# A change to a kernel

A Trainium2 kernel in Tile. Each change is traced through the code before it is run; then its result is given, and at the end why.

## The inputs

From the reference program:

~~~python
D_MODEL = 1024
BATCH = 1
SEQ = 512
DEPTH = 1
N_META = 16
D_FF = 2816
EPS = 1e-6
FOURIER_GROUPS = 8
FOURIER_GROUP_DIM = 64
D_FOURIER = FOURIER_GROUPS * FOURIER_GROUP_DIM
D_SCONV = 512
SCONV_WIDTH = 3
DN_HEADS = 4
DN_HEAD_DIM = 128
D_DN = DN_HEADS * DN_HEAD_DIM
DN_CONV_WIDTH = 3
CHUNK = 64
N_BRANCH = 3
PROJ_SIZES = (D_FOURIER, 3 * D_SCONV, 3 * D_DN, D_DN, 2 * DN_HEADS, 2 * DN_HEADS, N_BRANCH * D_MODEL)
D_IN_PROJ = D_FOURIER + 3 * D_SCONV + 3 * D_DN + D_DN + 4 * DN_HEADS + N_BRANCH * D_MODEL
kernel_name = "hybrid_fourier_shortconv_gdn_encoder"
_drawn_inputs = setup_inputs
def setup_inputs(seed: int = 0) -> dict:
    key = jax.random.key(seed)
    ks = jax.random.split(key, 20)
    f32 = jnp.float32
    def dense(k, shape, fan_in):
        return jax.random.normal(k, shape, f32) * fan_in ** -0.5
    x = jax.random.normal(ks[0], (BATCH, SEQ, D_MODEL), f32)
    meta_tokens = jax.random.normal(ks[1], (N_META, D_MODEL), f32)
    norm_gains = 1.0 + 0.05 * jax.random.normal(ks[2], (DEPTH, 6, D_MODEL), f32)
    ffn1_wi = dense(ks[3], (DEPTH, D_MODEL, 2 * D_FF), D_MODEL)
    ffn1_wo = dense(ks[4], (DEPTH, D_FF, D_MODEL), D_FF)
    ffn2_wi = dense(ks[5], (DEPTH, D_MODEL, 2 * D_FF), D_MODEL)
    ffn2_wo = dense(ks[6], (DEPTH, D_FF, D_MODEL), D_FF)
    w_in = dense(ks[7], (DEPTH, D_MODEL, D_IN_PROJ), D_MODEL)
    sconv_w = dense(ks[8], (DEPTH, SCONV_WIDTH, D_SCONV), SCONV_WIDTH)
    dn_conv_w = dense(ks[9], (DEPTH, DN_CONV_WIDTH, 3 * D_DN), DN_CONV_WIDTH)
    dn_A_log = jnp.log(jax.random.uniform(ks[10], (DEPTH, 2, DN_HEADS), f32, 1.0, 16.0))
    dt = jnp.exp(jax.random.uniform(ks[11], (DEPTH, 2, DN_HEADS), f32,
                                    math.log(1e-3), math.log(1e-1)))
    dn_dt_bias = dt + jnp.log(-jnp.expm1(-dt))
    dn_norm = 1.0 + 0.05 * jax.random.normal(ks[12], (DEPTH, DN_HEAD_DIM), f32)
    w_fourier = dense(ks[13], (DEPTH, D_FOURIER, D_MODEL), D_FOURIER)
    w_sconv_out = dense(ks[14], (DEPTH, D_SCONV, D_MODEL), D_SCONV)
    w_dn_out = dense(ks[15], (DEPTH, D_DN, D_MODEL), D_DN)
    w_out = dense(ks[16], (DEPTH, D_MODEL, D_MODEL), D_MODEL)
    return {"x": x, "meta_tokens": meta_tokens, "norm_gains": norm_gains,
            "ffn1_wi": ffn1_wi, "ffn1_wo": ffn1_wo, "ffn2_wi": ffn2_wi, "ffn2_wo": ffn2_wo,
            "w_in": w_in, "sconv_w": sconv_w, "dn_conv_w": dn_conv_w, "dn_A_log": dn_A_log,
            "dn_dt_bias": dn_dt_bias, "dn_norm": dn_norm, "w_fourier": w_fourier,
            "w_sconv_out": w_sconv_out, "w_dn_out": w_dn_out, "w_out": w_out}
def setup_inputs(seed=0):
    import zlib
    import numpy as np
    out = dict(_drawn_inputs(seed))
    spreads = {}
    factors = {'dn_norm': 3.975}
    for name, (base, spread) in spreads.items():
        noise = np.random.default_rng([zlib.crc32(name.encode()), seed]).standard_normal(out[name].shape)
        drawn = base * np.exp(spread * noise) if base else spread * noise
        out[name] = __import__('jax').numpy.asarray(drawn.astype(out[name].dtype))
    for name, factor in factors.items():
        out[name] = (out[name] * factor).astype(out[name].dtype)
    return out
~~~

## The kernel

This version passes the check below. Parts that the changes do not touch are left out, as marked.

~~~python
import math
from contextlib import ExitStack
import numpy as np
import concourse.bass as bass
import concourse.tile as tile
from concourse import bass_utils, mybir
F32 = mybir.dt.float32
F32R = mybir.dt.float32r
I32 = mybir.dt.int32
AF = mybir.ActivationFunctionType
ALU = mybir.AluOpType
PSUM = bass.MemoryType.PSUM
DRAM = bass.MemoryType.DRAM
P = 128
NM = 16
S = 512
L = S + NM
D = 1024
FF = 2816
KD = D // P
KF = FF // P
HN = L // 2
NH = 4
EPS = 1e-6
# ... lines 25 to 31 stand in the diff
AB = 3.0
KB = 5
SB0 = 4
SB1 = 5
FIN = 10.0
FV = 4.0
KN = 13.0
SC = 1.8
# ... lines 40 to 47 left out
NFOLD = L // 2 + 1
# ... lines 49 to 57 left out
def constants():
    c = np.zeros((P, NCONST), np.float32)
    def put(n, a):
        o, w = _C[n]
        c[:, o:o + w] = a
    i = np.arange(P)
    same = (i[:, None] // 64) == (i[None, :] // 64)
    put("triF", same & (i[:, None] <= i[None, :]))
    put("triB", same & (i[:, None] >= i[None, :]))
    put("bones", same)
    put("sel0", (i[:, None] < 64) & np.ones((1, P), bool))
    put("sel1", (i[:, None] >= 64) & np.ones((1, P), bool))
    q = np.arange(64)
    put("i64", (i[:, None] % 64) == q[None, :])
    put("mF", np.where((i[:, None] % 64) <= q[None, :], 0.0, -1e30))
    put("mB", np.where((i[:, None] % 64) >= q[None, :], 0.0, -1e30))
    put("mrow", (i < NM)[:, None])
    put("epsc", np.full((P, 1), EPS))
    ang = 2 * np.pi * (np.outer(q, q) % 64) / 64
    sc = 1.0 / math.sqrt(L * 64)
    for n, f in (("c64", np.cos(ang)), ("s64", np.sin(ang))):
# ... lines 79 to 81 left out
        put(n, b)
    n = np.arange(3 * P)
    k = np.arange(NTAB)
    a2 = 2 * np.pi * (np.outer(n, k) % L) / L
# ... lines 86 to 88 left out
class Cols:
    def __init__(self, a, m, b, joined):
        self.u = slice(a, b)
        self.halves = (slice(a, m), slice(m, b))
        self.joined = joined
ALLC = Cols(0, HN, L, False)
NEAR = Cols(NM - 4, HN + 6, L, False)
REAL = Cols(NM, NM + S // 2, L, True)
class Out:
    def __init__(self, full, half):
        self.full, self.half = full, half
# ... lines 100 to 102 left out
    def matmul(self, out, lhsT, rhs, **kw):
        n = 1
        for d in rhs.shape[1:]:
            n *= d
        m = 1
        for d in lhsT.shape[1:]:
            m *= d
        if rhs.dtype == F32R:
            self.at += max(0.107, n / 2400 + 0.0025)
        else:
            self.at += 4 * max(0.0535 * m / P, n / 2400)
        return self.e.matmul(out, lhsT, rhs, **kw)
    def transpose(self, *a):
        self.at += 0.109
        return self.e.transpose(*a)
class K:
    def __init__(self, tc, A, ctx):
        self.tc, self.nc, self.A = tc, tc.nc, A
        self.n = 0
        self.sides = []
# ... lines 123 to 128 stand in the diff
        self.pb = e(tc.tile_pool(name="pb", bufs=4, space=PSUM))
        self.pd = e(tc.tile_pool(name="pd", bufs=4, space=PSUM))
    def uid(self, s):
        self.n += 1
        return f"{s}_{self.n}"
    def t(self, pool, tag, shape, dt=F32, bufs=None):
        kw = {} if bufs is None else {"bufs": bufs}
        return pool.tile(shape, dt, tag=tag, name=self.uid(tag), **kw)
    def big(self):
        return self.t(self.pb, "pb", [P, 512])
    def dnp(self):
        return self.t(self.pd, "pd", [P, 512])
# ... lines 141 to 143 left out
    def xtile(self, dt=F32R):
        return self.t(self.xp, "x", [P, KD, L], dt, 2)
    def htile(self):
        return self.t(self.xp, "h", [P, KD, L])
    def ytile(self, shape=None, dt=F32):
        return self.t(self.xp, "y", shape or [P, KD, HN], dt, 2)
    def small(self):
        return self.t(self.tp, "s", [P, HN], F32, 2)
    def side(self, gen, wait):
        self.sides.append([self.T.at + wait, gen])
    def tick(self):
        for s in list(self.sides):
            if s[0] <= self.T.at:
                w = next(s[1], None)
                if w is None:
                    self.sides.remove(s)
                else:
                    s[0] = self.T.at + w
    def drain_to(self, name):
        while any(g.__name__ == name for _, g in self.sides):
            self.T.at = max(self.T.at, min(s[0] for s in self.sides))
            self.tick()
    def drain(self):
# ... lines 167 to 178 stand in the diff
        return h, l
    def split(self, h, l, src):
        self.nc.scalar.copy(h, src)
        self.nc.vector.tensor_tensor(l, src, h.bitcast(F32), op=ALU.subtract)
    def mm(self, views, w, x, wk, xk, start, stop):
        (h, l), (xh, xl) = w, x
        for i, (a, b) in enumerate(((h, xh), (h, xl), (l, xh))):
            for p, c in views:
                self.T.matmul(p, a[:, wk], b[:, xk, c], start=start and i == 0, stop=stop and i == 2)
    def outs(self, C, new=None):
        new = new or self.big
        if C.joined:
            b = new()
            w = S // 2
            return Out([(b, C.u)], [(b[:, i * w:(i + 1) * w], C.halves[i]) for i in range(2)])
        v = [(new()[:, :c.stop - c.start], c) for c in C.halves]
        return Out(v, v)
    def unit(self, src, x, C, nk=KD, new=None):
        w, o = self.load(src, nk), self.outs(C, new)
        for k in range(nk):
            if k:
                self.tick()
            self.mm(o.full, w, x, k, k, k == 0, k == nk - 1)
        return o
    def stat(self, parts):
        nc, T = self.nc, self.T
# ... lines 205 to 208 left out
        b = self.dnp()
        for i, (acc, _) in enumerate(parts):
            for j in range(n):
                T.matmul(b[:q, i * n + j:i * n + j + 1], acc[:, j * q:(j + 1) * q], self.ones[:, :1], start=True, stop=True)
# ... lines 213 to 215 left out
        for i, (_, dst) in enumerate(parts):
            b = self.dnp()
# ... lines 218 to 220 left out
            nc.scalar.copy(dst, b[:, :w])
    def root(self, ps, dst):
        self.nc.scalar.activation(dst, ps, AF.Sqrt, bias=self.eps[:ps.shape[0]])
        self.nc.vector.reciprocal(dst, dst)
    def xstat(self, C, hT, rx):
        V, ACT = self.nc.vector, self.nc.scalar
        W = C.halves[0].stop - C.halves[0].start
        parts = []
        for c in C.halves:
            acc = self.t(self.tp, "acc", [P, HN], F32, 2)[:, :W]
            ACT.activation(acc, hT[:, 0, c], AF.Square)
            for k in range(1, KD):
                sq = self.t(self.tp, "sx", [P, HN], F32, 2)[:, :W]
                ACT.activation(sq, hT[:, k, c], AF.Square)
                V.tensor_tensor(acc, acc, sq, op=ALU.add)
            parts.append((acc, rx[:, c]))
        def gen():
            for acc, dst in parts:
                ps = self.dnp()[:, :W]
                self.T.matmul(ps, self.ones, acc, start=True, stop=True)
                self.root(ps, dst)
            yield 0.0
        self.side(gen(), XW)
    def start_y(self, C):
        W = C.halves[0].stop - C.halves[0].start
        y = [self.ytile() for _ in range(2)]
        acc = [self.t(self.tp, "acc", [P, HN], F32, 2)[:, :W] for _ in range(2)]
        return y, acc
    def evict_y(self, ya, m, ps, gain=None, table=KD - 2, more=False):
        y, acc = ya
        ACT, V = self.nc.scalar, self.nc.vector
        for i, p in ps:
            w = acc[i].shape[1]
            if more:
                V.tensor_tensor(y[i][:, m, :w], y[i][:, m, :w], p, op=ALU.add)
                p = y[i][:, m, :w]
            elif gain is None:
                ACT.copy(y[i][:, m, :w], p)
            else:
                ACT.activation(y[i][:, m, :w], p, AF.Copy, scale=self.gains[:, gain, m:m + 1])
            if m == 0:
                ACT.activation(acc[i], p, AF.Square)
            else:
                sq = self.t(self.tp, "sy", [P, HN], F32, 1)[:, :w]
                ACT.activation(sq, p, AF.Square)
                V.tensor_tensor(acc[i], acc[i], sq, op=ALU.add)
            if more and gain is not None:
                ACT.activation(p, p, AF.Copy, scale=self.gains[:, gain, m:m + 1])
        if m == table:
            ACT.activation(self.junk, acc[0][:, :1], AF.Sqrt)
    def part(self, tile, x, c, w, ahead=None):
        m, flat = tile
        p = self.big()[:, :w]
        for i, (wt, a, b) in enumerate(flat):
            if ahead:
                ahead()
            self.mm([(p, c)], wt, x, a, b, i == 0, i == len(flat) - 1)
        return p
    def start(self, xT, gpre, srcs):
        nc, T, C = self.nc, self.T, ALLC
        V, ACT = nc.vector, nc.scalar
        hT = self.htile()
        x = (self.xtile(), self.xtile())
        self.rx = rx = self.t(self.tp, "rx", [P, L])
        ys = [self.ytile() for _ in range(2)]
        ws = [(ys[i // 2][:, :, (i % 2) * P:(i % 2 + 1) * P], self.t(self.wp, "wh", [P, KD, P], F32R),
               self.t(self.wp, "wl", [P, KD, P], F32R)) for i in range(len(srcs))]
        pieces = [slice(0, 1), slice(1, 2), slice(2, 4), slice(4, 6), slice(6, 8)]
        with self.tc.high_priority():
            for n, q in enumerate(pieces):
                nc.sync.dma_start(hT[:, q], xT[:, q])
                nc.sync.dma_start(ws[0][0][:, q], srcs[0][:, q])
                if n == 0:
                    nc.sync.dma_start(self.gains, self.A["gains"])
                for src, (st, _, _) in zip(srcs[1:], ws[1:]):
                    nc.sync.dma_start(st[:, q], src[:, q])
            for q in pieces:
                for i, (st, h, l) in enumerate(ws):
                    ACT.copy(h[:, q], st[:, q])
                    V.tensor_tensor(l[:, q], st[:, q], h[:, q].bitcast(F32), op=ALU.subtract)
                    if i == 0:
                        for k in range(q.start, q.stop):
                            g = self.gains[:, gpre, k:k + 1]
                            ACT.activation(x[0][:, k], hT[:, k], AF.Copy, scale=g)
                            V.scalar_tensor_tensor(x[1][:, k], hT[:, k], g, x[0][:, k].bitcast(F32),
                                                   op0=ALU.mult, op1=ALU.subtract)
        nc.sync.dma_start(self.ident, self.A["ident"])
        warm = self.dnp()
        for _ in range(WARM):
            T.matmul(warm[:, :P], self.ones, self.ones, start=True, stop=True)
        os = [self.outs(C), self.outs(C), self.outs(C, self.dnp)]
        order = [(j, k) for k in range(KB) for j in range(3)] + [(j, k) for j in range(3) for k in range(KB, KD)]
        for j, k in order:
# ... lines 314 to 320 stand in the diff
        r = self.t(self.tp, "r", [P, L])
        x = (self.xtile(), self.xtile())
        self.rx = rx = self.t(self.tp, "rx", [P, L])
        def step(i, k):
            c = C.halves[i]
            t = self.small()[:, :W]
# ... lines 327 to 332 stand in the diff
                                   op0=ALU.mult, op1=ALU.subtract)
        tiles, tx, tc, more = tail()
        for t in tiles:
            self.evict_y(ya, t[0], [(0, self.part(t, tx, tc[0], W))], table=tiles[0][0] - 1, more=more)
        post = [self.stat([(ya[1][i], r[:, C.halves[i]])]) for i in range(2)]
        def early():
            for _ in range(5):
                yield
            next(post[0])
            for _ in range(4):
                yield
            next(post[0], None)
# ... lines 345 to 347 left out
        for t in tiles:
            self.evict_y(ya, t[0], [(1, self.part(t, tx, tc[1], W, lambda: next(e, None)))], table=-1, more=more)
        for k in range(3, KD):
            step(0, k)
        switch()
        ws = [self.load(a) for a in nxt]
        os = [self.outs(C), self.outs(C), self.outs(C, self.dnp)]
        LAG = 2
        for i in range(KD + LAG):
            if i in (SB0, SB1):
                next(post[1], None)
            for j in range(3):
                k = i - (LAG if j == 2 else 0)
                if 0 <= k < KD:
                    self.mm(os[j].half[:1], ws[j], x, k, k, k == 0, k == KD - 1)
        for k in range(KD):
            step(1, k)
            for j in range(3):
                self.mm(os[j].half[1:], ws[j], x, k, k, k == 0, k == KD - 1)
        self.xstat(C, hT, rx)
        return x, os
    def finish(self, hT, ya, tail, out):
        nc, T = self.nc, self.T
        V, ACT = nc.vector, nc.scalar
        W = S // 2
        cA, cB = REAL.halves
        y, acc = ya
        tiles, tx, tc, more = tail()
# ... lines 376 to 378 left out
        r = self.t(self.tp, "r", [P, L])
        rt = self.t(self.tp, "rt", [P, 8])
        two = lambda a: a.rearrange("p k l -> p (k l)")[:, :2 * D].rearrange("p (t f) -> p t f", t=2)
        hB, oB = two(self.xtile(F32)), two(self.xtile(F32))
        ident = self.ident
        yT = []
        for t in tiles:
            self.evict_y(ya, t[0], [(0, self.part(t, tx, tc[0], W))], 5, -1, more)
        bs = []
        def early():
            for _ in range(5):
                yield
            st = self.stat([(acc[0], r[:, cA])])
            next(st)
            for _ in range(4):
                yield
            next(st, None)
            for k in range(KD):
                t = self.small()
                V.tensor_tensor(t[:, :W], y[0][:, k, :W], r[:, cA], op=ALU.mult)
                V.tensor_tensor(hT[:, k, cA], hT[:, k, cA], t[:, :W], op=ALU.add)
                (nc.sync if k % 2 else nc.scalar).dma_start(outA[:, k], hT[:, k, cA])
            for _ in range(2):
                yield
            for t in range(2):
                for f in range(2):
                    b = self.big()
                    for i in range(4):
                        T.transpose(b[:, i * P:(i + 1) * P],
                                    hT[:, 4 * f + i, cB.start + t * P:cB.start + (t + 1) * P], ident)
                        if i % 2:
                            yield
                    ACT.copy(hB[:, t, f * 512:(f + 1) * 512], b)
            bs.extend(self.big() for _ in range(2))
            yT.extend([self.dnp() for _ in range(2)] for _ in range(2))
# ... lines 414 to 418 left out
            for t in range(2):
                T.matmul(bs[t][:, :1], acc[1][:, t * P:(t + 1) * P], self.ones[:, :1], start=True, stop=False)
        e = early()
        for t in tiles[:-1]:
            self.evict_y(ya, t[0], [(1, self.part(t, tx, tc[1], W, lambda: next(e, None)))], 5, -1, more)
        p = self.part(tiles[-1], tx, tc[1], W, lambda: next(e, None))
        for _ in e:
# ... lines 426 to 428 left out
        V.tensor_tensor(z, z, p, op=ALU.add)
        ACT.activation(sq[:, :W], z, AF.Square)
        ACT.activation(z, z, AF.Copy, scale=self.gains[:, 5, last:last + 1])
# ... lines 432 to 436 left out
        for t in range(2):
            for f in range(2):
                c = slice(f * 512, (f + 1) * 512)
                V.scalar_tensor_tensor(oB[:, t, c], yT[t][f], rt[:, t:t + 1], hB[:, t, c], op0=ALU.mult, op1=ALU.add)
                (nc.sync if f else nc.scalar).dma_start(outB[:, t, c], oB[:, t, c])
    def scaled(self, dst, o, off=0):
        for p, c in o.full:
            self.nc.vector.tensor_tensor(dst[:, c.start + off:c.stop + off], p, self.rx[:, c], op=ALU.mult)
    def raw(self, dst, o, off=0):
        for p, c in o.full:
            self.nc.scalar.copy(dst[:, c.start + off:c.stop + off], p)
    def open_ffn(self):
        ctx = ExitStack()
# ... lines 450 to 490 stand in the diff
        return X, rest
    def pair_load(self, w1, w2):
        nc = self.nc
# ... lines 494 to 501 stand in the diff
            nc.sync.dma_start(fb[:, lo], w1[:, hi])
            nc.sync.dma_start(fc[:, hi], w2[:, hi])
            def put(f, a, b, w=KD, tag="w", pool=self.wp, bufs=None):
                h = self.t(pool, tag + "h", [P, w, P], F32R, bufs)
                l = self.t(pool, tag + "l", [P, w, P], F32R, bufs)
                self.split(h, l, f[:, :w])
                for n, q in ((a, lo), (b, hi)):
                    if n:
                        out[n] = (h[:, q], l[:, q])
            V.tensor_tensor(fa[:, hi], fa[:, lo], fd[:, hi], op=ALU.add)
            put(fa, 1, 5)
            V.tensor_tensor(fb[:, hi], fa[:, hi], fc[:, hi], op=ALU.add)
            put(fb, 2, 6)
            V.tensor_tensor(fc[:, lo], fd[:, hi], fc[:, hi], op=ALU.add)
            put(fc, 7, 3)
# ... lines 517 to 537 stand in the diff
            self.raw(t, o)
        o, o2, o3 = (self.unit(wi[i], x, C, new=n) for i, n in ((KF + 1, None), (2, None), (KF + 2, self.dnp)))
        self.drain()
# ... lines 541 to 564 stand in the diff
                for i, (p, q) in enumerate(((wh, xh), (wh, xl), (wl, xh))):
                    T.matmul(bank, p[:, k], q[:, k], start=start and k == 0 and i == 0, stop=k == 3 and i == 2,
# ... lines 567 to 664 stand in the diff
        mp = self.mp = ctx.enter_context(tc.tile_pool(name="mp", bufs=1))
        self.dr = ctx.enter_context(tc.tile_pool(name="dr", bufs=1, space=DRAM))
        self.dctx = ctx.enter_context(ExitStack())
        self.dp = self.dctx.enter_context(tc.tile_pool(name="dp", bufs=1))
        self.t3 = lambda: self.t(mp, "t3", [P, 530], F32, 6)
        self.t2 = lambda: self.t(mp, "t2", [P, 512], F32, 4)
        self.const = self.t(mp, "const", [P, NCONST])
        nc.sync.dma_start(self.const, A["const"])
        self.convw = self.t(mp, "convw", [P, 16, 3])
        nc.sync.dma_start(self.convw, A["convw"])
        self.dnpar = self.t(mp, "dnpar", [P, 17])
        nc.sync.dma_start(self.dnpar, A["dnpar"])
        return ctx
    def mixer(self, pre, hT):
        nc, A = self.nc, self.A
        x, os = pre
        self.x = x
        self.keep = self.t(self.dr, "keep", [P, KD, S])
        nc.sync.dma_start(self.keep, hT[:, :, NM:])
        self.tab = self.t(self.mp, "tabz", [P, 2, 3, NTAB])
        nc.sync.dma_start(self.tab, A["tab"])
        partial = self.htile()[:, :, :S]
        self.beta = None
        self.ssq = self.t(self.mp, "ssq", [P, 4, 4])
        st = self.dn_new(0)
        raws = [self.t3() for _ in range(3)]
        for b, o in zip(raws, os):
            self.raw(b, o, 1)
        o = self.unit(A["wab"], x, ALLC)
        o2 = self.unit(A["win"][17], x, NEAR)
        o3 = self.unit(A["win"][24], x, ALLC, new=self.dnp)
# ... lines 696 to 698 left out
        self.scaled(q1, o2, 1)
        for b in raws:
            v = b[:, 1:L + 1]
            nc.vector.tensor_tensor(v, v, self.rx, op=ALU.mult)
        ks = [self.qkv(st, 1, j, self.act(0, 1, j, raws[j])) for j in range(2)]
        v0 = self.t3()
        self.scaled(v0, o3, 1)
        self.rx2 = self.t(self.tp, "r", [P, L])
        nc.vector.tensor_tensor(self.rx2, self.rx, self.rx, op=ALU.mult)
        def front():
            kn = self.knorm(st, ks)
            yield next(kn)
            next(kn, None)
# ... lines 712 to 717 left out
        sh, sl = self.ytile([P, 4, S], F32R), self.ytile([P, 4, S], F32R)
# ... lines 719 to 723 left out
        self.branch(1, A["wsc"], (sh, sl), partial, True)
        kk = [self.pre(1, 1, j) for j in range(2)]
        qq = [self.pre(1, 0, j) for j in range(2)]
        self.drain()
        st = self.dn_new(1)
        self.side(self.knorm(st, [self.qkv(st, 1, j, kk[j]) for j in range(2)]), 0.0)
# ... lines 730 to 734 left out
        fh, fl = self.ytile([P, 4, S], F32R), self.ytile([P, 4, S], F32R)
        for q in range(4):
            o = self.unit(A["win"][q], x, ALLC)
# ... lines 738 to 755 left out
        def ready():
# ... lines 757 to 760 left out
            mm = self.dctx.enter_context(self.tc.tile_pool(name="mm", bufs=1))
            return self.t(mm, "mh", [P, KD, S], F32R), self.t(mm, "ml", [P, KD, S], F32R)
        mh, ml = self.branch(2, A["wdn"], (dh, dl), partial, last=last, ready=ready)
        hT = self.htile()
        nc.sync.dma_start(hT[:, :, NM:], self.keep)
        ya = self.start_y(REAL)
        CS = Cols(0, S // 2, S, True)
        NT = 3
# ... lines 769 to 774 left out
        def tail():
            ws = [(m, self.load(A["wout"][m])) for m in range(KD - NT, KD)]
            return [(m, [(w, k, k) for k in range(KD)]) for m, w in ws], (mh, ml), CS.halves, False
        return hT, ya, tail
    def branch(self, n, w, v, partial, first=False, last=None, ready=None):
# ... lines 780 to 787 left out
        def value(m, g, out):
            wt, ps = self.load(w[m], 4), self.big()
# ... lines 790 to 852 left out
    def sconv(self, q, sh, sl):
        nc, A = self.nc, self.A
# ... lines 855 to 867 left out
        nc.vector.tensor_tensor(t, t, o.full[0][0], op=ALU.mult)
# ... lines 869 to 875 left out
    def ab(self, ab):
# ... lines 877 to 883 left out
        W = [P, 4, 2, 5]
# ... lines 885 to 890 left out
        for dst, o in ((beta, 0), (la, 8)):
            for r, ts in ((P, slice(0, 4)), (16, slice(4, 5))):
                for d in range(2):
                    src = pt[:r, 0:80].rearrange("p (t k) -> p k t", t=5)[:, o + 4 * d:o + 4 * d + 4, ts]
# ... lines 895 to 898 left out
        V, ACT = nc.vector, nc.scalar
        V.tensor_tensor(la, la, b8(8), op=ALU.add)
# ... lines 901 to 903 left out
        ACT.activation(be, be, AF.Exp, scale=-1.0)
        V.tensor_scalar(f(beta), f(beta), 1.0, None, op0=ALU.add)
        V.reciprocal(f(beta), f(beta))
        V.tensor_scalar(f(s), f(e), 2.0, None, op0=ALU.add)
        V.reciprocal(f(s), f(s))
        V.tensor_tensor(f(s), f(s), f(e), op=ALU.mult)
        V.tensor_tensor(f(s2), f(s), f(s), op=ALU.mult)
        NT = 8
# ... lines 912 to 914 left out
        V.scalar_tensor_tensor(f(pl), f(pl), 1.0, f(s), op0=ALU.add, op1=ALU.mult)
        V.tensor_scalar(f(la), f(la), 0.0, None, op0=ALU.max)
        g = new("g")
        V.scalar_tensor_tensor(f(g), f(pl), 2.0, f(la), op0=ALU.mult, op1=ALU.add)
# ... lines 919 to 926 left out
        gc = new("gc")
# ... lines 928 to 931 left out
        gl = self.t(mp, "gl", [P, 2, 4, 2, 5])
# ... lines 933 to 936 left out
        self.beta, self.gc, self.eg, self.neg_eg, self.ekl, self.gl = beta, gc, eg, neg_eg, ekl, gl
# ... lines 938 to 945 left out
    def pre(self, r, kind, j):
# ... lines 947 to 957 left out
    def qkv(self, st, kind, j, u):
        nc = self.nc
        V, ACT, T = nc.vector, nc.scalar, self.T
# ... lines 961 to 992 left out
    def knorm(self, st, ks):
        nc = self.nc
        V, ACT, T = nc.vector, nc.scalar, self.T
# ... lines 996 to 1031 left out
    def rsqrt(self, dst, src, scale=1.0):
        V = self.nc.vector
        x, t = (self.t(self.mp, "rs", [P, 10], F32, 4)[:, :src.shape[1]] for _ in range(2))
        V.tensor_scalar(x, src, scale, EPS, op0=ALU.mult, op1=ALU.add)
        i = dst.bitcast(I32)
        V.tensor_scalar(i, x.bitcast(I32), 1, None, op0=ALU.logical_shift_right)
        V.tensor_scalar(i, i, -1.0, float(0x5f3759df), op0=ALU.mult, op1=ALU.add)
        for _ in range(3):
# ... lines 1040 to 1042 left out
    def dn_core(self, st, slack):
# ... lines 1044 to 1046 left out
        V, ACT, T = nc.vector, nc.scalar, self.T
# ... lines 1048 to 1050 left out
        beta, gc, eg, neg_eg, ekl = (m4(a) for a in (self.beta, self.gc, self.eg, self.neg_eg, self.ekl))
        gl = self.gl[:, :, hs].rearrange("p a h d t -> p a (h d) t")
        B4 = [P, 4, 4, 64]
        b4 = lambda a: a[:, :, 0:4, None].to_broadcast(B4)
# ... lines 1055 to 1077 left out
        V.tensor_tensor(A_, E, b4(beta), op=ALU.mult)
# ... lines 1079 to 1096 left out
        G = [P, 16, 32]
# ... lines 1098 to 1178 left out
        b, b2 = self.dnp(), self.dnp()
# ... lines 1180 to 1198 left out
        for s in range(8):
# ... lines 1200 to 1224 left out
            for j, d, hd, c, t, hf, X, Y, has in info:
                T.matmul(b[X, hd * P:(hd + 1) * P], Z[X, hd, t], vt[X, hd] if has else vn[X, j, t], start=True, stop=True)
            v1 = self.t(dp, "vp", [P, 4, P], F32, 2)
            for j, d, hd, c, t, hf, X, Y, has in info:
                ACT.activation(v1[X, hd], b[X, hd * P:(hd + 1) * P], AF.Copy, scale=beta[X, hd, t:t + 1])
            yield SC
            b = self.dnp()
            if s < 7:
                bS = [self.dnp(), self.dnp()]
                for j, d, hd, c, t, hf, X, Y, has in info:
                    T.matmul(bS[d][:, j * P:(j + 1) * P], kd[X, (s // 2) % 2, hd], v1[X, hd], start=True, stop=True)
            for j, d, hd, c, t, hf, X, Y, has in info:
                T.matmul(b[X, hd * P:(hd + 1) * P], at[X, hd, t], v1[X, hd], start=True, stop=True)
            if s < 7:
                for j, d, hd, c, t, hf, X, Y, has in info:
                    if has:
                        V.scalar_tensor_tensor(Sst[:, hd], Sst[:, hd], gl[:, hf, hd, t:t + 1], bS[d][:, j * P:(j + 1) * P],
                                               op0=ALU.mult, op1=ALU.add)
                    else:
                        V.tensor_copy(Sst[:, hd], bS[d][:, j * P:(j + 1) * P])
            for j, d, hd, c, t, hf, X, Y, has in info:
                o = b[X, hd * P:(hd + 1) * P]
                if has or not first:
                    V.tensor_tensor(O[X, j, t], O[X, j, t], o, op=ALU.add)
                else:
                    ACT.copy(O[X, j, t], o)
# ... lines 1251 to 1254 left out
    def dn_finish(self, r, sz):
        nc = self.nc
        V, ACT, T = nc.vector, nc.scalar, self.T
# ... lines 1258 to 1267 left out
        V.tensor_tensor(ss, ss, rq, op=ALU.mult)
        V.tensor_tensor(ss, ss, rq, op=ALU.mult)
        ro = self.t(self.mp, "rq", [P, 2, 4], F32, 2)
        self.rsqrt(f(ro), f(ss), 1.0 / P)
        V.tensor_tensor(ro, ro, rq, op=ALU.mult)
# ... lines 1273 to 1275 left out
        for j in range(2):
            b = self.dnp()
# ... lines 1278 to 1282 left out
def body(tc, A):
    nc = tc.nc
    with ExitStack() as ctx:
        k = K(tc, A, ctx)
        ctx.enter_context(tc.manual_schedule(engines={mybir.EngineType.PE}))
        k.dn_out = {}
        k.gains = k.t(k.cp, "gains", [P, 6, KD])
        k.ones = k.t(k.cp, "ones", [P, P])
        nc.vector.memset(k.ones, 1.0 / D)
        k.ident = k.t(k.cp, "ident", [P, P])
        k.junk = k.t(k.cp, "junk", [P, 1])
        k.eps = k.t(k.cp, "eps", [P, 1])
        nc.vector.memset(k.eps, EPS)
        pools = k.open_ffn()
        wi, wo = A["wi1"], A["wo1"]
# ... lines 1298 to 1304 stand in the diff
            pools = k.open_mixer()
        pre = k.edge(ALLC, hT, ya, 1, 2, tail, to_mixer, [A["win"][20], A["win"][21], A["win"][16]])
        hT, ya, tail = k.mixer(pre, hT)
        def to_ffn():
            nonlocal pools
# ... lines 1310 to 1317 stand in the diff
    k, m = w.shape
    return np.ascontiguousarray(w.reshape(k // P, P, m // P, P).transpose(2, 1, 0, 3))
def prep(i):
    i = {k: np.asarray(v) for k, v in i.items()}
    h = np.concatenate([i["meta_tokens"], i["x"][0]], 0)
    w = i["w_in"][0]
    wab = np.zeros((D, P), np.float32)
    wab[:, :16] = w[:, 4096:4112]
# ... lines 1326 to 1328 left out
    return {
        "xT": np.ascontiguousarray(h.T.reshape(KD, P, L).transpose(1, 0, 2)),
        "gains": np.ascontiguousarray(i["norm_gains"][0].reshape(6, KD, P).transpose(2, 0, 1)),
# ... lines 1332 to 1337 left out
            [hd(i["dn_A_log"][0]), hd(i["dn_dt_bias"][0]), i["dn_norm"][0][:, None]], 1)),
        "wf": lay(i["w_fourier"][0]), "wsc": lay(i["w_sconv_out"][0]), "wdn": lay(i["w_dn_out"][0]),
        "wout": lay(i["w_out"][0]),
    }
def unlay(o):
    n = KD * S // 2
    a = o[:, :n].reshape(P, KD, S // 2).transpose(2, 1, 0).reshape(S // 2, D)
    b = o[:, n:].reshape(P, 2, D).transpose(1, 0, 2).reshape(S // 2, D)
# ... lines 1346 to 1352 stand in the diff
        args[name] = nc.dram_tensor(f"in_{name}", a.shape, mybir.dt.from_np(a.dtype), kind="ExternalInput").ap()
    args["out"] = nc.dram_tensor("out_0", OUT, F32, kind="ExternalOutput").ap()
    with tile.TileContext(nc) as tc:
        body(tc, args)
    r = bass_utils.run_bass_kernel_spmd(nc, [arrays], core_ids=[0])
    got = r.results[0]["out_0"]
    return unlay(got)
~~~

## The check

Each version is built for the chip and then run in the instruction-level simulator with its race detector on. The run must end, and the outputs must be finite and agree with the reference within bounds. A version can fail by a data race, a semaphore race, a deadlock, NaN or inf, wrong values, a read of memory that it has not written, or a refusal by the build. The simulator fills memory that was never written with NaN and refuses most reads of bytes that still belong to an earlier tile. Tile gives a tile its slot at its first write; tiles of one tag take their slots in the order in which the code first writes them, while other ready work may be reordered; a deadlock over slots is found when the kernel is built. The race detector takes semaphore waits and drains, with what follows from them, as order. Queue order serves between TensorE's matmuls and transposes, except in the row-tile case below; on another engine it does not order a compute instruction's write after an earlier compute instruction's read, whatever the distance. It also counts as data races, when nothing orders them, two engines on one PSUM bank and 32-partition quadrant, reads included; two matmuls from different row tiles of one tiling mode into one bank and quadrant; and two Pool instructions in which different Q7 cores both read or both write the same 16 partitions, the cores being counted from each operand's start partition. A wait on an engine's compute instruction covers its earlier compute instructions. Most reads of SBUF or PSUM bytes last written under another tensor's name are refused, padding included.

## Change 1, to the kernel above

~~~diff
--- before.py
+++ after.py
@@ -25,7 +25,11 @@
 OUT = (P, KD * S)
 WARM = 9
 AHEAD = 150
-AHEAD2 = 150
+AHEAD2 = 200
+URGENT = 450
+CHUNKS = (range(0, 4), range(4, 8), range(8, 12), range(12, 17), range(17, 22))
+NU = max(len(c) for c in CHUNKS)
+FIRST = 5
 XW = 5.0
 KW = 9.0
 QW = 12.0
@@ -123,6 +127,7 @@
         self.T = Tensor(tc.nc)
         e = ctx.enter_context
         self.cp = e(tc.tile_pool(name="cp", bufs=1))
+        self.cp2 = e(tc.tile_pool(name="cp2", bufs=1, space=DRAM))
         self.xp = e(tc.tile_pool(name="xp", bufs=1))
         self.wp = e(tc.tile_pool(name="wp", bufs=3))
         self.tp = e(tc.tile_pool(name="tp", bufs=1))
@@ -167,12 +172,15 @@
         while self.sides:
             self.T.at = max(self.T.at, min(s[0] for s in self.sides))
             self.tick()
-    def load(self, src, nk=KD):
+    def load(self, src, nk=KD, second=False):
         nc = self.nc
         with self.tc.high_priority(AHEAD):
             st = self.t(self.wp, "ws", [P, KD, P], F32, 2)
-            h = self.t(self.wp, "wh", [P, KD, P], F32R)
-            l = self.t(self.wp, "wl", [P, KD, P], F32R)
+            if second:
+                h, l = (self.t(self.gp, n, [P, NU, P], F32R, 2) for n in ("uh", "ul"))
+            else:
+                h = self.t(self.wp, "wh", [P, KD, P], F32R)
+                l = self.t(self.wp, "wl", [P, KD, P], F32R)
             nc.sync.dma_start(st[:, :nk], src)
             nc.scalar.copy(h[:, :nk], st[:, :nk])
             nc.vector.tensor_tensor(l[:, :nk], st[:, :nk], h[:, :nk].bitcast(F32), op=ALU.subtract)
@@ -314,7 +322,7 @@
             self.mm(os[j].full, ws[j][1:], x, k, k, k == 0, k == KD - 1)
         self.xstat(C, hT, rx)
         return hT, (x, os)
-    def edge(self, C, hT, ya, gpost, gpre, tail, switch, nxt):
+    def edge(self, C, hT, ya, gpost, gpre, tail, switch, nxt, keep=None):
         nc = self.nc
         V, ACT = nc.vector, nc.scalar
         W = C.halves[0].stop - C.halves[0].start
@@ -327,6 +335,8 @@
             V.scalar_tensor_tensor(t, ya[0][i][:, k, :W], self.gains[:, gpost, k:k + 1], r[:, c],
                                    op0=ALU.mult, op1=ALU.mult)
             V.tensor_tensor(hT[:, k, c], hT[:, k, c], t, op=ALU.add)
+            if keep is not None:
+                nc.scalar.dma_start(keep[:, k, i * W:(i + 1) * W], hT[:, k, c])
             g = self.gains[:, gpre, k:k + 1]
             ACT.activation(x[0][:, k, c], hT[:, k, c], AF.Copy, scale=g)
             V.scalar_tensor_tensor(x[1][:, k, c], hT[:, k, c], g, x[0][:, k, c].bitcast(F32),
@@ -450,41 +460,32 @@
         self.gp = ctx.enter_context(self.tc.tile_pool(name=self.uid("gp"), bufs=1))
         return ctx
     def ev(self):
-        return self.t(self.gp, "ev", [P, 2, L], F32, 3)
+        return self.t(self.gp, "ev", [P, 2, L], F32, 2)
     def seven(self, hT, C, gpre):
-        nc = self.nc
-        V, ACT = nc.vector, nc.scalar
+        V, ACT = self.nc.vector, self.nc.scalar
         W = C.halves[0].stop - C.halves[0].start
-        xn = [self.ytile() for _ in range(2)]
         for k in range(KD):
-            for i, c in enumerate(C.halves):
-                V.scalar_tensor_tensor(xn[i][:, k, :W], hT[:, k, c], self.gains[:, gpre, k:k + 1], self.rx[:, c],
-                                       op0=ALU.mult, op1=ALU.mult)
-        A11, A12 = xn[0][:, 0:4, :W], xn[0][:, 4:8, :W]
-        A21, A22 = xn[1][:, 0:4, :W], xn[1][:, 4:8, :W]
+            V.scalar_tensor_tensor(hT[:, k, C.u], hT[:, k, C.u], self.gains[:, gpre, k:k + 1], self.rx[:, C.u],
+                                   op0=ALU.mult, op1=ALU.mult)
+        (A11, A12), (A21, A22) = ((hT[:, 0:4, c], hT[:, 4:8, c]) for c in C.halves)
         h3, l3 = (self.t(self.gp, n, [P, 3, 4, HN], F32R) for n in ("h3", "l3"))
-        stage = lambda: self.ev().rearrange("p a c -> p (a c)").rearrange("p (k c) -> p k c", k=4)[:, :, :W]
+        s = self.ev().rearrange("p a c -> p (a c)").rearrange("p (k c) -> p k c", k=4)[:, :, :W]
         X = {}
         def put(n, h, l, src):
             self.split(h, l, src)
             X[n] = (h, l)
         put(1, h3[:, 0, :, :W], l3[:, 0, :, :W], A11)
-        s5 = stage()
-        V.tensor_tensor(s5, A21, A22, op=ALU.subtract)
-        put(5, h3[:, 1, :, :W], l3[:, 1, :, :W], s5)
+        V.tensor_tensor(s, A21, A22, op=ALU.subtract)
+        put(5, h3[:, 1, :, :W], l3[:, 1, :, :W], s)
         put(2, h3[:, 2, :, :W], l3[:, 2, :, :W], A12)
+        V.scalar_tensor_tensor(s, s, -1.0, A11, op0=ALU.mult, op1=ALU.subtract)
+        V.tensor_tensor(A21, A11, A21, op=ALU.add)
+        V.scalar_tensor_tensor(A12, A12, -1.0, s, op0=ALU.mult, op1=ALU.subtract)
         def rest():
             h4, l4 = (self.xtile().rearrange("p a c -> p (a c)").rearrange("p (b k c) -> p b k c", b=4, k=4)[..., :W]
                       for _ in range(2))
-            s6 = stage()
-            V.scalar_tensor_tensor(s6, s5, -1.0, A11, op0=ALU.mult, op1=ALU.subtract)
-            put(6, h4[:, 0], l4[:, 0], s6)
-            s7 = stage()
-            V.tensor_tensor(s7, A11, A21, op=ALU.add)
-            put(7, h4[:, 1], l4[:, 1], s7)
-            s3 = stage()
-            V.scalar_tensor_tensor(s3, A12, -1.0, s6, op0=ALU.mult, op1=ALU.subtract)
-            put(3, h4[:, 2], l4[:, 2], s3)
+            for i, (n, a) in enumerate(((6, s), (7, A21), (3, A12))):
+                put(n, h4[:, i], l4[:, i], a)
             ACT.mul(h4[:, 3], A22, -1.0)
             V.scalar_tensor_tensor(l4[:, 3], A22, -1.0, h4[:, 3].bitcast(F32), op0=ALU.mult, op1=ALU.subtract)
             X[4] = (h4[:, 3], l4[:, 3])
@@ -494,8 +495,7 @@
         V = nc.vector
         out = {}
         with self.tc.high_priority(AHEAD2):
-            fa, fb, fc = (self.t(self.gp, "wf", [P, KD, P], F32, 4) for _ in range(3))
-            fd = self.t(self.wp, "ws", [P, KD, P], F32, 2)
+            fa, fb, fc, fd = (self.t(self.gp, "wf", [P, KD, P], F32, 4) for _ in range(4))
             lo, hi = slice(0, 4), slice(4, 8)
             nc.sync.dma_start(fa[:, lo], w1[:, lo])
             nc.sync.dma_start(fd[:, hi], w2[:, lo])
@@ -517,21 +517,23 @@
             V.tensor_tensor(fd[:, lo], fb[:, hi], fb[:, lo], op=ALU.add)
             put(fd, 4, None, 4, "w4", self.gp, 1)
         return out
-    def ffn(self, pre, wi, wo, C, hT, gpre, gain=None):
+    def ffn(self, pre, wi, wo, C, hT, gpre, again, gain=None):
         nc = self.nc
         V, ACT, T = nc.vector, nc.scalar, self.T
         x, os = pre
         u = C.u
         W = C.halves[0].stop - C.halves[0].start
-        chunks = [range(0, 6), range(6, 14), range(14, KF)]
-        def gtiles():
-            return tuple(self.t(self.gp, n, [P, KD, L], F32R) for n in ("gh", "gl"))
-        def pair(g, m, a, b):
+        G = {}
+        urgent = lambda: self.tc.high_priority(URGENT)
+        def pair(m, a, b):
+            ci = next(i for i, c in enumerate(CHUNKS) if m in c)
+            if ci not in G:
+                G[ci] = tuple(self.t(self.gp, n, [P, NU, L], F32R, 2) for n in ("gh", "gl"))
+            g, j = G[ci], m - CHUNKS[ci].start
             V.tensor_tensor(a, a, b, op=ALU.mult)
-            self.split(g[0][:, m, u], g[1][:, m, u], a)
+            self.split(g[0][:, j, u], g[1][:, j, u], a)
         def silu(a):
             ACT.activation(a[:, u], a[:, u], AF.Silu)
-        g = gtiles()
         e0, e1 = self.ev(), self.ev()
         a, b, a1, b1 = e0[:, 0], e0[:, 1], e1[:, 0], e1[:, 1]
         for t, o in zip((a, b, a1), os):
@@ -541,24 +543,73 @@
         for t in (a, b):
             V.tensor_tensor(t[:, u], t[:, u], self.rx[:, u], op=ALU.mult)
         silu(a)
-        pair(g, 0, a[:, u], b[:, u])
+        pair(0, a[:, u], b[:, u])
         V.tensor_tensor(a1[:, u], a1[:, u], self.rx[:, u], op=ALU.mult)
         silu(a1)
         self.scaled(b1, o)
-        pair(g, 1, a1[:, u], b1[:, u])
+        pair(1, a1[:, u], b1[:, u])
         e = self.ev()
         self.scaled(e[:, 0], o2)
         silu(e[:, 0])
         self.scaled(e[:, 1], o3)
-        pair(g, 2, e[:, 0, u], e[:, 1, u])
+        pair(2, e[:, 0, u], e[:, 1, u])
+        e = self.ev()
+        o, o2 = self.unit(wi[3], x, C), self.unit(wi[KF + 3], x, C)
+        with urgent():
+            self.scaled(e[:, 0], o)
+            silu(e[:, 0])
+            self.scaled(e[:, 1], o2)
+            pair(3, e[:, 0, u], e[:, 1, u])
         X, rest = self.seven(hT, C, gpre)
-        e = self.ev()
-        self.scaled(e[:, 0], self.unit(wi[3], x, C))
-        silu(e[:, 0])
-        self.scaled(e[:, 1], self.unit(wi[KF + 3], x, C))
-        pair(g, 3, e[:, 0, u], e[:, 1, u])
-        seeded = [self.dnp()[:, :W] for _ in range(3)]
-        seeds = [seeded[:2], seeded[2:]]
+        rest()
+        ya = self.start_y(C)
+        later = []
+        def second(ci, m, w):
+            n = len(CHUNKS[ci])
+            final = ci == len(CHUNKS) - 1
+            o = self.outs(C)
+            def ks(r):
+                for k in r:
+                    self.mm(o.full, w, G[ci], k, k, k == 0, k == n - 1)
+            def evict():
+                ps = [(i, p) for i, (p, _) in enumerate(o.half)]
+                with urgent():
+                    if final:
+                        return self.evict_y(ya, m, ps, gain, more=True)
+                    for i, p in ps:
+                        y = ya[0][i][:, m, :W]
+                        if ci:
+                            V.tensor_tensor(y, y, p, op=ALU.add)
+                        else:
+                            ACT.copy(y, p)
+            return ks, evict, n
+        def whole(ci, m, small=True):
+            ks, evict, n = second(ci, m, self.load(wo[m][:, CHUNKS[ci].start:CHUNKS[ci].stop], len(CHUNKS[ci]), small))
+            ks(range(n))
+            evict()
+        def between(a, b):
+            ks, evict, n = a()
+            ks(range(n - 1))
+            ks2, evict2, _ = b()
+            ks2(range(n - 1))
+            ks([n - 1])
+            evict()
+            ks2([n - 1])
+            evict2()
+        def get(ci, m, small=True):
+            return lambda: second(ci, m, self.load(wo[m][:, CHUNKS[ci].start:CHUNKS[ci].stop], len(CHUNKS[ci]), small))
+        between(get(0, 0), get(0, 1))
+        for m in range(2, FIRST):
+            whole(0, m)
+        later = [(0, m) for m in range(FIRST, KD)]
+        acc = 0.0
+        def slot(rate):
+            nonlocal acc
+            acc += rate
+            if acc >= 0.999 and later:
+                acc -= 1.0
+                whole(*later.pop(0))
+        bank0, *bank1, bank2 = (self.dnp()[:, :W] for _ in range(4))
         def product(n, st, bank, start):
             (wh, wl), (xh, xl) = st.w[n], X[n]
             for k in range(4):
@@ -567,98 +618,89 @@
                              skip_group_check=True)
         class Pair:
             pass
-        count = 0
-        def begin(m):
-            nonlocal count
+        def one(m):
             st = Pair()
             st.m, st.w = m, self.pair_load(wi[m], wi[KF + m])
-            if not count:
-                for s in seeded:
-                    T.matmul(s, st.w[1][0][:, 0], X[1][0][:, 0], start=True, stop=True)
-            st.b0, st.b1, st.b2 = self.big()[:, :W], seeds[0][count % 2], seeds[1][0]
-            count += 1
-            st.ev = self.ev()
-            product(1, st, st.b0, True)
-            ACT.copy(st.b1, st.b0)
+            if m == CHUNKS[1].start:
+                for b in (*bank1, bank2):
+                    T.matmul(b, st.w[1][0][:, 0], X[1][0][:, 0], start=True, stop=True)
+            st.b1 = bank1[m % 2]
+            product(1, st, bank0, True)
+            with urgent():
+                ACT.copy(st.b1, bank0)
             return st
         def five(st):
             b4 = self.big()[:, :W]
             product(5, st, b4, True)
             st.p5 = self.t(self.gp, "p5", [P, HN], F32, 2)[:, :W]
-            ACT.copy(st.p5, b4)
+            with urgent():
+                ACT.copy(st.p5, b4)
         def two(st):
-            product(2, st, st.b0, False)
-            ACT.activation(st.ev[:, 0, :W], st.b0, AF.Silu)
+            product(2, st, bank0, False)
+            st.ev = self.ev()
+            with urgent():
+                ACT.activation(st.ev[:, 0, :W], bank0, AF.Silu)
         def six(st):
             product(6, st, st.b1, False)
-            ACT.copy(st.b2, st.b1)
+            with urgent():
+                ACT.copy(bank2, st.b1)
         def seven(st):
-            product(7, st, st.b2, False)
-            V.tensor_tensor(st.ev[:, 1, W:2 * W], st.b2, st.p5, op=ALU.add)
+            product(7, st, bank2, False)
+            with urgent():
+                V.tensor_tensor(st.ev[:, 1, W:2 * W], bank2, st.p5, op=ALU.add)
             product(3, st, st.b1, False)
-            V.scalar_tensor_tensor(st.ev[:, 1, :W], st.b1, -1.0, st.p5, op0=ALU.mult, op1=ALU.subtract)
-        def four(st, g, m):
-            product(4, st, st.b2, False)
-            ACT.activation(st.ev[:, 0, W:2 * W], st.b2, AF.Silu, scale=-1.0)
-            pair(g, m, st.ev[:, 0, :2 * W], st.ev[:, 1, :2 * W])
-        ya = None
-        for ci, ms in enumerate(chunks):
-            final = ci == len(chunks) - 1
-            gc, k0, n = g, ms.start, len(ms)
-            def leave(st):
-                seven(st)
-                four(st, gc, st.m - k0)
-            st = None
-            for m in ms:
-                if m < 4:
-                    continue
-                nxt = begin(m)
+            with urgent():
+                V.scalar_tensor_tensor(st.ev[:, 1, :W], st.b1, -1.0, st.p5, op0=ALU.mult, op1=ALU.subtract)
+        def four(st):
+            product(4, st, bank2, False)
+            with urgent():
+                ACT.activation(st.ev[:, 0, W:2 * W], bank2, AF.Silu, scale=-1.0)
+                pair(st.m, st.ev[:, 0, :2 * W], st.ev[:, 1, :2 * W])
+        st = None
+        back = list(range(KD))
+        for ci in range(1, len(CHUNKS)):
+            n = len(CHUNKS[ci])
+            for m in CHUNKS[ci]:
+                if m == CHUNKS[ci].start + 1:
+                    while later:
+                        whole(*later.pop(0))
+                    acc = 0.0
+                    if ci > 1:
+                        later = [(ci - 1, i) for i in range(KD)]
+                    else:
+                        later = [(0, i) for i in range(FIRST, KD)]
+                rate = (KD if ci > 1 else KD - FIRST) / (2.0 * n)
+                nxt = one(m)
+                five(nxt)
+                slot(rate)
                 if st:
                     seven(st)
-                five(nxt)
+                slot(rate)
+                two(nxt)
                 if st:
-                    four(st, gc, st.m - k0)
-                two(nxt)
-                if m == 4:
-                    rest()
+                    four(st)
                 six(nxt)
                 st = nxt
-            if ya is None:
-                ya = self.start_y(C)
-            ahead = []
-            for m in range(KD - 3 if final else KD):
-                o, w = self.outs(C), self.load(wo[m][:, k0:k0 + n], n)
-                def ks(r, o=o, w=w):
-                    for k in r:
-                        self.mm(o.full, w, gc, k, k, k == 0, k == n - 1)
-                def evict(m=m, o=o):
-                    ps = [(i, p) for i, (p, _) in enumerate(o.half)]
-                    if final:
-                        return self.evict_y(ya, m, ps, gain, more=True)
-                    for i, p in ps:
-                        y = ya[0][i][:, m, :W]
-                        if ci:
-                            V.tensor_tensor(y, y, p, op=ALU.add)
-                        else:
-                            ACT.copy(y, p)
-                if m < 2:
-                    ks(range(n - 1))
-                    ahead.append((ks, evict))
-                    if m == 0:
-                        leave(st)
-                    else:
-                        for f, e in ahead:
-                            f([n - 1])
-                            e()
-                else:
-                    ks(range(n))
-                    evict()
-            if not final:
-                g = gtiles()
+                if m == CHUNKS[2].start:
+                    hT = self.htile()
+                if ci >= 2 and back:
+                    for k in back[:2]:
+                        nc.sync.dma_start(hT[:, k, u], again[:, k])
+                    back = back[2:]
+        slot(1.0)
+        seven(st)
+        while later:
+            whole(*later.pop(0))
+        four(st)
+        fin = len(CHUNKS) - 1
+        between(get(fin, 0, False), get(fin, 1, False))
+        for m in range(2, KD - 3):
+            whole(fin, m, False)
         def tail():
-            ws = [(m, self.load(wo[m][:, k0:k0 + n], n)) for m in range(KD - 3, KD)]
-            return [(m, [(w, k, k) for k in range(n)]) for m, w in ws], gc, C.halves, True
-        return ya, tail
+            c = CHUNKS[fin]
+            ws = [(m, self.load(wo[m][:, c.start:c.stop], len(c), m < KD - 1)) for m in range(KD - 3, KD)]
+            return [(m, [(w, k, k) for k in range(len(c))]) for m, w in ws], G[fin], C.halves, True
+        return hT, ya, tail
     def open_mixer(self):
         ctx = ExitStack()
         tc, nc, A = self.tc, self.nc, self.A
@@ -1298,7 +1340,7 @@
         hT, pre = k.start(A["xT"], 0, [wi[0], wi[KF], wi[1]])
         for g in (1, 5):
             nc.vector.tensor_scalar(k.gains[:, g], k.gains[:, g], 0.5, None, op0=ALU.mult)
-        ya, tail = k.ffn(pre, wi, wo, ALLC, hT, 0)
+        hT, ya, tail = k.ffn(pre, wi, wo, ALLC, hT, 0, A["xT"])
         def to_mixer():
             nonlocal pools
             pools.close()
@@ -1310,8 +1352,9 @@
             pools.close()
             pools = k.open_ffn()
         wi, wo = A["wi2"], A["wo2"]
-        pre = k.edge(REAL, hT, ya, 3, 4, tail, to_ffn, [wi[0], wi[KF], wi[1]])
-        ya, tail = k.ffn(pre, wi, wo, REAL, hT, 4, 5)
+        k.keep = k.t(k.cp2, "keep", [P, KD, S])
+        pre = k.edge(REAL, hT, ya, 3, 4, tail, to_ffn, [wi[0], wi[KF], wi[1]], k.keep)
+        hT, ya, tail = k.ffn(pre, wi, wo, REAL, hT, 4, k.keep, 5)
         k.finish(hT, ya, tail, A["out"])
         pools.close()
 def lay(w):
@@ -1346,7 +1389,7 @@
     return np.ascontiguousarray(np.concatenate([a, b], 0)[None])
 def kernel(**inputs):
     import concourse.bacc as _bacc
-    nc = _bacc.Bacc("TRN2", target_bir_lowering=False, num_devices=1)
+    nc = _bacc.Bacc("TRN2", target_bir_lowering=False, num_devices=1, dynamic_dma_scratch_size=1024)
     arrays, args = {}, {}
     for name, a in prep(inputs).items():
         arrays[f"in_{name}"] = a
~~~

### Trace

1. The hunks in order.
- Constants: `AHEAD2` 200, `URGENT`, `CHUNKS` of 4, 4, 4, 5, 5, so `NU` = 5; `FIRST` = 5.
- `K`: DRAM pool `cp2`.
- `load`: `second` takes tags "uh", "ul" from `gp`, [P,5,P], 2 slots.
- `edge`: `keep` argument; a ScalarE-queue DMA stores `hT[:, k, c]` in `step`.
- `ev`: 3 slots become 2.
- `seven`: normalises `hT` in place, one stage tile `s`, overwrites `A21` and `A12`.
- `pair_load`: `fd` joins tag "wf", four tiles on 4 slots.
- `ffn`: `G[ci]` on "gh"/"gl" with 2 slots; `second`, `whole`, `between`, `later`, `slot`; four fixed `dnp` banks; a new `htile` reloaded from `again`.
- `body`: passes `A["xT"]` and `k.keep`; scratch size 1024.

2. Does the in-place `seven` keep the operands? `s` = A21−A22 is split into X[5] first. Then `s` = −s−A11, the old `s6`. `A21` = A11+A21 is the old `s7`, written after its only other reader, the subtract. `A12` = −A12−s is the old `s3`, written after `put(2, ...)` has read `A12`. `A11` and `A22` stay unchanged for `put(1)` and X[4]. The seven operands equal the old ones.

3. Do the 2 "ev" slots suffice? `e0`, `e1` are first written by `raw`; the third `e` takes the slot of `e0` after `pair(0)`, the fourth that of `e1` after `pair(1)`, and `s` that of the third after `pair(2)`. `rest()` runs at once and finishes with `s`. In the loop, `two(nxt)` makes ev(m) while ev(m−1) is live until `four(st)`: two live. ev(m−2) was released by `four` in trip m−1. Two slots hold them.

4. `keep` shapes. REAL halves are 16:272 and 272:528, W = 256. `keep[:, k, i*W:(i+1)*W]` over i = 0, 1 covers 0:512. The reload `hT[:, k, u]` with u = 16:528 is 512 wide against `again[:, k]` 512 wide; for the first FFN u = 0:528 against `xT[:, k]`, 528 wide. `back` starts at m = 8 and loads k = 0,1 / 2,3 / 4,5 / 6,7 at m = 8..11. The old "h" tile was last read in `rest()`, long before. `step(1, k)` covers all k and `step(0, k)` covers 3..7; `step(0, 0..2)` lies in lines left out. `k.keep` is rebound after `mixer` has issued its own reload of `self.keep`.

5. PSUM banks. `bank0`, `bank1[0]`, `bank1[1]`, `bank2` take all 4 "pd" slots. At m = 4 = `CHUNKS[1].start` three `start=True` matmuls set the written-bits of `bank1` and `bank2` over `:W`. The Trainium skill, "PSUM — Partial Sum Buffer", states that ScalarE writes leave the bits alone and a matmul without the first flag adds where they are set, so `ACT.copy(st.b1, bank0)` followed by `product(6, ..., False)` adds onto the seed. `bank0` is restarted in `one(m)` after `two(m−1)` read it. `six(nxt)` overwrites `bank2` after `four(st)` in the same trip. The seeds hold.

6. The `G` slots. `four(st)` of pair 8 runs in trip 9 and first writes G[2], which needs the slot of G[0]. The flush at `m == CHUNKS[ci].start + 1` runs at the top of trip 9, before it. Likewise G[3] in trip 13 follows the flush of chunk 1, and G[4] in trip 18 the flush of chunk 2. Chunk ci−1 is queued at `start + 1`, but its last pair is finished by `four(st)` in trip `start`, so G[ci−1] is complete when read. No slot cycle shows here.

7. Is every (chunk, m) second matmul issued exactly once? Before the loop: `between(get(0, 0), get(0, 1))`, then `whole(0, m)` for m = 2, 3, 4, then `later = [(0, 5), (0, 6), (0, 7)]`, `acc = 0.0`.
- Trip m = 4, ci = 1: rate = 3/8 = 0.375. Two `slot` calls give acc = 0.75, below 0.999; nothing is popped.
- Trip m = 5 = `CHUNKS[1].start + 1`: `while later: whole(*later.pop(0))` issues (0,5), (0,6), (0,7). Then the `else` branch sets `later = [(0, i) for i in range(FIRST, KD)]`, the same three again, and acc = 0.
- m = 5: acc 0.375, 0.75. m = 6: 1.125 pops (0,5), 0.125, then 0.5. m = 7: 0.875, then 1.25 pops (0,6), 0.25.
- m = 8, ci = 2: rate = 8/8 = 1.0; acc 1.25 pops (0,7); `later` is empty.
So (0,5), (0,6), (0,7) are each issued twice.

8. Does the repetition double the sum? In `evict`, `final` is false and `ci` = 0, so the branch is `ACT.copy(y, p)`: an overwrite with the same value, since each `second` takes new `outs(C)` banks and starts with `k == 0`. An overwrite harms only if an add came in between. Chunk 1 is first queued at m = 9, after the last repeat at m = 8. The repeats also read G[0] before G[2] takes its slot in trip 9. The repeats cost time and change no value.

9. The remaining chunks.
- m = 9: `later` = chunk 1, rate 1.0; two pops in each of m = 9, 10, 11, six in all. m = 12, rate 0.8: acc 0.8, then 1.6 pops (1,6). m = 13 flushes (1,7).
- Chunk 2 is queued at 13; m = 13..17 give ten slots of 0.8, total 8.0; any remainder is flushed at 18.
- Chunk 3 is queued at 18; eight slots give six pops, `slot(1.0)` one more, the `while later` the last.
- `four(st)` finishes pair 21, then `between(get(fin, 0..1))`, `whole` for m = 2..4, `tail` for 5..7 with `more` True. m = 0 is evicted first, which initialises `acc`.
Each of chunks 1 to 4 is added once per m.

10. Weight slots. `between` holds two "uh"/"ul" tiles: 2 slots. `tail` loads m = 5, 6 on "uh" and m = 7 on "wh"; three live tiles over two tags. In `edge`, `self.load(a) for a in nxt` wants three "wh" slots after `switch()`, when the tail parts are already issued. `between` needs four "pb" banks for ALLC; `outs` of the pair-3 units were evicted before it. In the loop `b4` is copied at once and `whole` takes two. In `pair_load`, fa..fd fill the 4 "wf" slots, and the next pair follows their splits. "ws" now serves `load` and no longer `fd`.

11. Space in `gp`, bytes per partition. Old: gh+gl 33792, ev 12672, wf 16384. New: gh+gl 4×10560 = 42240, ev 8448, wf 16384, uh+ul 4×2560 = 10240. Growth is 8448 − 4224 + 10240 = 14464 bytes. The Trainium skill, "SBUF — State Buffer", gives the descriptor scratch as 16 KiB per partition; a size of 1024 frees 15360 bytes, 896 more than the growth. Printed DMAs use only `nc.sync` and `nc.scalar`, which need no such ring. The mixer lines left out are not visible, and the full total cannot be formed.

12. Weighing. The one irregularity, the repeated chunk-0 tiles, is an overwrite with equal values before any add. Slots on "ev", "gh", "uh", "pd" are released ahead of their next first write in code order, and the space growth fits within the freed scratch. The riskiest new access is the first write of G[2] into the slot of G[0], closed by `while later: whole(*later.pop(0))` at `m == CHUNKS[ci].start + 1` and the last repeat at m = 8. A build-time slot deadlock under the raised priorities, or a refusal for space, remains possible but is not shown by a printed line. The forecast is a pass.

Verdict before the run: it passes the check (chance of passing: 70 in 100).

### Result

The version passed the check. It also gave the right result on a Trainium2 chip.

## Why change 1 passed

A near version read memory that it had not written, or went out of bounds:

~~~text
RuntimeError: Attempt to read data for sbuf tensor h_300_2295 (id: 239) accessed memory that's potentially conflicting with
  - h_220_1705 (line 141, 
~~~

From that version to this one:

~~~diff
--- before.py
+++ after.py
@@ -670,5 +670,5 @@
                     else:
                         later = [(0, i) for i in range(FIRST, KD)]
-                rate = KD / (2.0 * n) if ci > 1 or m > CHUNKS[1].start else 0.0
+                rate = (KD if ci > 1 else KD - FIRST) / (2.0 * n)
                 nxt = one(m)
                 five(nxt)
@@ -682,5 +682,5 @@
                 six(nxt)
                 st = nxt
-                if ci == 2 and back:
+                if m == CHUNKS[2].start:
                     hT = self.htile()
                 if ci >= 2 and back:
~~~

`seven` now overwrites `hT` in place, so `ffn` must rebuild the residual; it does so in a fresh "h" tile. The reload is spread over four trips: `back[:2]` gives k = 0,1 / 2,3 / 4,5 / 6,7 at m = 8, 9, 10, 11.

All eight rows must land in the tile that `ffn` returns. The line `if m == CHUNKS[2].start: hT = self.htile()` ensures this: it is true only at m = 8, so one tile receives all four pairs before `edge` or `finish` reads it.

The near version tested `if ci == 2 and back:`, true at m = 8, 9, 10 and 11. It made four tiles on tag "h", whose pool has `bufs=1`. The tile returned held only k = 6, 7. Rows 0 to 5 were last written under earlier names.

The deciding rule is the check's: most reads of SBUF or PSUM bytes last written under another tensor's name are refused. The message fits it, with a read of `h_300_2295` conflicting with `h_220_1705`, both of tag "h". The message does not name the reader; it is likely `V.tensor_tensor(hT[:, k, c], hT[:, k, c], t, op=ALU.add)` in `edge`. The near version on a chip: not run. The passing version gave the right result on the chip.

The trace in hindsight. Step 10 is wrong on one point: the last `between` passes `False` to `get`, so its two weight tiles are on "wh"/"wl", with 3 slots, not on "uh"/"ul"; Steps 6 to 9 carried the forecast; their slot order and pop counts recount correctly. Step 4 counted the reload, k pairs at m = 8..11, but did not test that `htile()` runs once, the condition on which the near version failed; step 12 named G[2] as the riskiest access instead. Step 4 rested on left-out lines for `step(0, 0..2)`. Step 11 assumed that the scratch size counts bytes per partition against 16 KiB and formed no total. The result settles both open doubts: the build found no slot deadlock and refused nothing for space.

To carry over. Where a tile is refilled piecewise over several loop trips, count the trips on which its `tile()` call runs, and check that every piece lands in the one tile that later code reads.
